# A change to a kernel

A Trainium2 kernel in Tile. Each change is traced through the code before it is run; then its result is given, and at the end why.

## The inputs

From the reference program:

~~~python
D_MODEL = 1024
BATCH = 1
SEQ = 256
DEPTH = 2
N_HEADS = 16
HEAD_DIM = D_MODEL // N_HEADS
N_KV_HEADS = 4
GROUP = N_HEADS // N_KV_HEADS
ROT_DIM = HEAD_DIM // 4
ROPE_THETA = 500000.0
WINDOW = 128
BLOCK = 128
CONV_WIDTH = D_MODEL
CONV_K = 3
D_FF = -(-8 * D_MODEL // (3 * 256)) * 256
Q_W = N_HEADS * HEAD_DIM
KV_W = N_KV_HEADS * HEAD_DIM
IN_COLS = Q_W + 2 * KV_W + 3 * CONV_WIDTH + 2 * D_MODEL
RMS_EPS = 1e-6
NEG_INF = -1e30
CHUNK = 64
N_A_LAYERS = DEPTH // 2
N_B_LAYERS = DEPTH - N_A_LAYERS
EPS = 1e-6
MA_HEADS = 8
MA_QK = 64
MA_V = D_MODEL // MA_HEADS
MA_CONV = 4
MA_QK_COLS = 2 * MA_HEADS * MA_QK
MA_PROJ = MA_QK_COLS + 2 * D_MODEL + 2 * MA_HEADS
SB_HEADS = 16
SB_DIM = D_MODEL // SB_HEADS
SB_BLOCK = 128
PEER_HEADS = 8
PEER_NKEYS = 128
PEER_EXPERTS = PEER_NKEYS * PEER_NKEYS
PEER_QDIM = 256
PEER_TOPK = 16
PEER_BLOCK = 128
_drawn_inputs = setup_inputs
def setup_inputs(seed=0):
    out = dict(first_inputs(seed))
    for name, value in second_inputs(seed + 1).items():
        if name != "x":
            out[name + "_2"] = value
    return out
def setup_inputs(seed=0):
    import zlib
    import numpy as np
    out = dict(_drawn_inputs(seed))
    spreads = {}
    factors = {'attn_sink': 8.0,
     'ada_b_2': 8.0,
     'norm_mix_g_2': 8.0,
     'norm_ffn_g_2': 8.0,
     'ma_hnorm_g_2': 8.0,
     'kv_ada_b_2': 8.0,
     'kv_norm_g_2': 8.0,
     'k_norm_g_2': 8.0,
     'sb_q_norm_g_2': 8.0}
    for name, (base, spread) in spreads.items():
        noise = np.random.default_rng([zlib.crc32(name.encode()), seed]).standard_normal(out[name].shape)
        drawn = base * np.exp(spread * noise) if base else spread * noise
        out[name] = __import__('jax').numpy.asarray(drawn.astype(out[name].dtype))
    for name, factor in factors.items():
        out[name] = (out[name] * factor).astype(out[name].dtype)
    return out
~~~

## The kernel

This version passes the check below. Parts that the changes do not touch are left out, as marked.

~~~python
from contextlib import ExitStack
import concourse.bass as bass
import concourse.tile as tile
from concourse import mybir
from concourse._compat import with_exitstack
F32 = mybir.dt.float32
BF16 = mybir.dt.bfloat16
F16 = mybir.dt.float16
F32R = mybir.dt.float32r
U32 = mybir.dt.uint32
AF = mybir.ActivationFunctionType
ALU = mybir.AluOpType
AX = mybir.AxisListType
D = 1024
S = 256
NT = 2
KD = D // 128
FF = 2816
KF = FF // 128
EPS = 1e-6
ROOT = 32.0
assert ROOT * ROOT == D
WSCALE = 32768.0
FIRST_HI, FIRST_LO = "aaaa", "vvvv"
FREE, LAST = 4, 6
TG = 32
NG = 128 // TG
AHOLD, HOLD, PACE = 24, 10, 85
NEG = -1e30
def bc(ap, shape):
    return ap.to_broadcast(shape)
class Norm:
    def __init__(self, net, gain, b=None, pool=None, twin=None):
        self.twin = twin
        self.net, self.gain, self.b = net, gain, b
        self.pool = pool or net.hp
        self.sp = net.np
    def prepare(self):
        net = self.net
        if self.b is None:
            self.a = net.np.tile([128, KD], F32, tag="gain", name="gain", bufs=2)
            net.nc.sync.dma_start(self.a, net.d[self.gain[0]][self.gain[1]])
        else:
            self.ab = self.sp.tile([128, D], F32, tag="ab", name="ab")
            net.nc.sync.dma_start(self.ab, self.gain)
        return self
    def begin(self):
        self.h = [self.pool.tile([128, KD, S], F32R, tag=n, name=n) for n in ("hhi", "hlo")]
        if self.b is not None:
            self.xa = [self.sp.tile([128, D], F32, tag=f"xa{t}", name="xa") for t in range(NT)]
        self.r = self.twin.r if self.twin else []
        self.ss = [self.net.sm.tile([128, 2], F32, tag="ss", name="ss") for t in range(NT)]
    def half(self, t, c):
        net, nc = self.net, self.net.nc
        if not hasattr(self, "h"):
            self.begin()
        s = slice(c * 512, (c + 1) * 512)
        if not self.twin:
            junk = net.np.tile([128, 512], BF16, tag="junk", name="junk")
            nc.scalar.activation(junk, net.x[t][:, s], AF.Square, accum_out=self.ss[t][:, c:c + 1])
        if not self.twin and c == 0:
            nc.vector.tensor_scalar(self.ss[t][:, 0:1], self.ss[t][:, 0:1], D * EPS, None, op0=ALU.add)
        if self.b is not None:
            nc.vector.tensor_tensor(self.xa[t][:, s], net.x[t][:, s], self.ab[:, s], op=ALU.mult)
    def finish(self, t, buf=None):
# ... lines 66 to 77 left out
        ps = [pool.tile([128, 4, 128], F32, tag=tag, name="tpx") for _ in range(2)]
# ... lines 79 to 91 left out
    def all(self):
        for t in range(NT):
            for c in range(2):
                self.half(t, c)
            self.finish(t, self.net.np.tile([128, D], F32, tag=("ab", "xa1")[t], name="xr") if self.b is None else None)
        return self.h
class Net:
    def __init__(self, ctx, tc, d):
        self.tc, self.nc, self.d = tc, tc.nc, d
        self.bg, self.calls, self.done, self.hold = [], 0, 0, 0
        self.gate, self.ahead = None, 0
        P = lambda name, bufs, **k: ctx.enter_context(tc.tile_pool(name=name, bufs=bufs, **k))
        self.const = P("const", 1)
        self.dram = P("dram", 1, space=bass.MemoryType.DRAM)
        self.np = P("np", 1)
        self.wraw = P("wraw", 4)
# ... lines 108 to 116 left out
        self.ident = self.const.tile([128, 128], F32, name="ident")
        self.x, self.early = [], []
        for t in range(NT):
            x = self.const.tile([128, D], F32, name=f"x{t}")
# ... lines 121 to 129 left out
        self.iota8 = self.const.tile([128, 16, 8], F16, name="iota8")
        self.iota4 = self.const.tile([128, 128, 4], F16, name="iota4")
        self.eps = self.const.tile([128, 1], F32, name="eps")
        nc.vector.memset(self.eps, EPS)
    def load_iota(self):
        nc, d = self.nc, self.d
        with self.tc.tile_pool(name="iota_f", bufs=1) as p:
            t = p.tile([128, 128], F32, name="iota_f")
            nc.sync.dma_start(t, d["c_iota"])
            nc.vector.tensor_copy(self.iota4, bc(t[:, :, None], [128, 128, 4]))
            nc.vector.tensor_copy(self.iota8, bc(t[:, 0:16, None], [128, 16, 8]))
    def scratch(self, ctx, name):
        self.scr = ctx.enter_context(self.tc.tile_pool(name=f"scr_{name}", bufs=2))
    def load(self, src):
        raw = self.wraw.tile([128, 1024], F32, tag="raw", name="raw")
        self.last_dma = self.nc.sync.dma_start(raw, src)
        return raw
    def split_w(self, src, lo_eng=None):
        nc = self.nc
        raw = self.early.pop(0) if self.early else self.load(src)
        hi = self.whi.tile([128, 1024], F32R, tag="hi", name="whi")
        lo = self.wlo.tile([128, 1024], F32R, tag="lo", name="wlo")
# ... lines 152 to 157 left out
        self.last_lo = lo_eng.tensor_tensor(lo, raw, hi.bitcast(F32), op=ALU.subtract)
        return hi, lo
    def mm3(self, out, lhs, rhs, start, stop):
        nc = self.nc
        nc.tensor.matmul(out, lhsT=lhs[0], rhs=rhs[0], start=start, stop=False)
        nc.tensor.matmul(out, lhsT=lhs[0], rhs=rhs[1], start=False, stop=False)
        return nc.tensor.matmul(out, lhsT=lhs[1], rhs=rhs[0], start=False, stop=stop)
    def mm3_pair(self, outs, lhss, rhss, start, stop):
        for i, (a, b) in enumerate(((0, 0), (0, 1), (1, 0))):
            for out, lhs, rhs in zip(outs, lhss, rhss):
                self.nc.tensor.matmul(out, lhsT=lhs[a], rhs=rhs[b], start=start and i == 0, stop=stop and i == 2)
    def pop(self):
        self.done += 1
        with self.tc.issue_after(self.last_dma.ins):
            self.bg.pop(0)()
    def tick(self):
        self.hold -= 1
        if self.hold >= 0:
            return
        self.calls += 1
        while self.bg and self.done * PACE < self.calls * 48:
            self.pop()
    def form_b(self, wsrc, act, nk=KD, bufs=None):
        w = self.split_w(wsrc)
        self.tick()
        out = self.ps.tile([128, S], F32, tag="mm", name="mmB")
        for k in range(nk):
            self.mm3(out, [v[:, k * 128:(k + 1) * 128] for v in w], [v[:, k, :] for v in act],
                     k == 0, k == nk - 1)
        return out
    def form_a(self, wsrcs, act, evac, n=512):
        ws = [self.split_w(s) for s in wsrcs]
        nk = 2 * len(ws)
        for t in range(NT):
            out = self.ps.tile([128, n], F32, tag="mm", name="mmA")
            for k in range(nk):
                w = ws[k // 2]
                c = (k % 2) * n
                self.mm3(out, [v[:, k, t * 128:(t + 1) * 128] for v in act], [v[:, c:c + n] for v in w],
                         k == 0, k == nk - 1)
            evac(t, out)
    def form_a_stream(self, wsrcs, act, evac, n=512):
        nk = 2 * len(wsrcs)
        outs = [self.ps.tile([128, n], F32, tag="mm", name="mmA") for _ in range(NT)]
        tail = len(wsrcs) - 4
        def mm(j, w, t):
            for kk in range(2):
                k = 2 * j + kk
                self.mm3(outs[t], [v[:, k, t * 128:(t + 1) * 128] for v in act],
                         [v[:, kk * n:kk * n + n] for v in w], k == 0, k == nk - 1)
# ... lines 208 to 218 left out
    def rstd(self, ss, n, scale):
        nc = self.nc
        r = self.sm.tile([128, n], F32, tag="rstd", name="rstd")
        nc.scalar.activation(r, ss, AF.Sqrt, bias=self.eps, scale=scale)
        nc.vector.reciprocal(r, r)
        return r
    def rstd2(self, ss):
        nc = self.nc
        r = self.sm.tile([128, 1], F32, tag="rstd1", name="rstd1", bufs=4)
        root = nc.scalar.activation(r, ss[:, 1:2], AF.Sqrt, bias=ss[:, 0:1])
        nc.vector.reciprocal(r, r)
        return r, root.ins
    def row(self, name, l, dst):
        src = self.d[name]
        n = dst.shape[-1]
        self.nc.sync.dma_start(dst, bass.AP(tensor=src.tensor, offset=src.offset + l * n, ap=[[0, 128], [1, n]]))
    def transpose_split(self, src, hi, lo, t, n=KD, scale=None):
        nc = self.nc
        for g in range(0, n, 4):
            p = self.pt.tile([128, 4, 128], F32, tag="tp", name="tps")
            m = min(4, n - g)
            for j in range(m):
                nc.tensor.transpose(p[:, j, :], src[:, (g + j) * 128:(g + j + 1) * 128], self.ident)
            oh, ol = hi[:, g:g + m, t * 128:(t + 1) * 128], lo[:, g:g + m, t * 128:(t + 1) * 128]
            nc.scalar.copy(oh, p[:, :m])
            nc.vector.tensor_tensor(ol, p[:, :m], oh.bitcast(F32), op=ALU.subtract)
    def post_norm_add(self, wsrcs, act, gname, nxt):
        nc, tc = self.nc, self.tc
        gb = self.scr.tile([128, D], F32, tag="gb", name="gb", bufs=1)
# ... lines 248 to 250 left out
        f = [self.scr.tile([128, D], F32, tag="f", name="f") for _ in range(NT)]
        ss = [self.sm.tile([128, 2], F32, tag="ss2", name="ss2") for _ in range(NT)]
        def evac(c):
            def go(t, out):
                s = slice(c * 512, (c + 1) * 512)
                junk = self.np.tile([128, 512], BF16, tag="junk", name="junk")
# ... lines 257 to 270 left out
            return go
        n = len(wsrcs) // 2
        for c in range(2):
            (self.form_a if n <= 4 else self.form_a_stream)(wsrcs[c * n:(c + 1) * n], act, evac(c))
        self.hold = HOLD
    def vec(self, name, l, n, pool, tag):
        t = pool.tile([128, n], F32, tag=tag, name=tag)
        self.nc.sync.dma_start(t, self.d[name][l])
        return t
    def first_layer(self, l, norm, nxt, setup=None):
        with ExitStack() as ctx:
            self._first_layer(ctx, l, norm, nxt, setup)
    def _first_layer(self, ctx, l, norm, nxt, setup):
        nc, tc, d = self.nc, self.tc, self.d
        self.scratch(ctx, f"f{l}")
        A = ctx.enter_context(tc.tile_pool(name=f"fa{l}", bufs=1))
        c2 = ctx.enter_context(ExitStack())
        A2 = c2.enter_context(tc.tile_pool(name=f"fmid{l}", bufs=1))
        B2 = c2.enter_context(tc.tile_pool(name=f"fmidb{l}", bufs=2))
        c1 = c2.enter_context(ExitStack())
        A1 = c1.enter_context(tc.tile_pool(name=f"fattn{l}", bufs=1))
        B = c1.enter_context(tc.tile_pool(name=f"fattnb{l}", bufs=2))
        h = norm.h
        qk = [A1.tile([128, 20, 64], F32, name=f"qk{t}") for t in range(NT)]
        vt = [[A1.tile([128, 4, 64], F32R, name=f"{n}{t}") for n in ("vthi", "vtlo")] for t in range(NT)]
        def ev_q(c):
            def go(t, out):
                nc.scalar.activation(qk[t][:, 8 * c:8 * c + 8, :], out, AF.Copy, scale=0.125)
            return go
        def ev_kv(t, out):
            nc.scalar.copy(qk[t][:, 16:20, :], out[:, 0:256])
            nc.scalar.copy(vt[t][0], out[:, 256:512])
            nc.vector.tensor_tensor(vt[t][1], out[:, 256:512], vt[t][0].bitcast(F32), op=ALU.subtract)
# ... lines 304 to 306 left out
        self.rope = A1.tile([128, NT, 2, 8], F32, name="rope")
        nc.sync.dma_start(self.rope, d["c_rope"])
        self.band = A1.tile([128, NT, S], F32, name="band")
        nc.sync.dma_start(self.band, d["c_band"])
        cw = self.vec("conv_w", l, 3 * KD, A, "cw")
        sink = A.tile([128, 16], F32, name="sink")
# ... lines 313 to 315 left out
        qT = [A1.tile([128, KD, S], F32R, name=n) for n in ("qThi", "qTlo")]
        kT = [A1.tile([128, 4, S], F32R, name=n) for n in ("kThi", "kTlo")]
        for t in range(NT):
# ... lines 319 to 321 left out
            r = [B.tile([128, 256], F32, tag="e", name=f"r{i}", bufs=6)[:, 0:160].rearrange("p (a b) -> p a b", b=8)
# ... lines 323 to 329 left out
            kd = B.tile([128, 4, 2, 64], F32, tag="pThi", name="kd", bufs=1)
            for i in range(2):
                nc.vector.tensor_copy(kd[:, :, i, :], qk[t][:, 16:20, :])
            for g in range(3):
                p = self.pt.tile([128, 4, 128], F32, tag="tp", name="tpq")
# ... lines 335 to 341 left out
        oT = [A2.tile([128, KD, S], F32R, name=n) for n in ("oThi", "oTlo")]
        def scores(t, g):
            mx = self.sm.tile([128, 4], F32, tag="mx", name="mx")
            nm = self.sm.tile([128, 4], F32, tag="nm", name="nm")
            sk = self.sm.tile([128, 4], F32, tag="sk", name="sk")
            dn = self.sm.tile([128, 4], F32, tag="dn", name="dn")
            scs = []
            sc2 = [self.pa.tile([128, 2, S], F32, tag="sc", name="sc") for j in range(2)]
# ... lines 350 to 354 left out
            for i in range(4):
                e = B.tile([128, S], F32, tag="e", name="e", bufs=6)
# ... lines 357 to 364 left out
        def values(t, g, nm, sk, dn, scs):
# ... lines 366 to 372 left out
            po = self.pa.tile([128, 2, 2, 128], F32, tag="sc", name="po")[0:64]
            for j in range(2):
                p = self.pt.tile([128, 2, 2, 128], F32, tag="tp", name="tpp")
# ... lines 376 to 378 left out
                pT = [B.tile([128, 2, 2, 128], F32R, tag=n, name=n, bufs=1) for n in ("pThi", "pTlo")]
# ... lines 380 to 389 left out
        pend = {}
        for i in range(len(todo) + 1):
            if i < len(todo):
                pend[i] = scores(*todo[i])
            if i:
                t, g = todo[i - 1]
                values(t, g, *pend.pop(i - 1))
        cv = [A2.tile([128, KD, S], F32R, name=n) for n in ("cvhi", "cvlo")]
        wb = d["w_gates"]
        def split(dst, c, src):
            nc.scalar.copy(dst[0][:, c, :], src)
            nc.vector.tensor_tensor(dst[1][:, c, :], src, dst[0][:, c, :].bitcast(F32), op=ALU.subtract)
        self.hold = AHOLD
        for c in range(KD):
            pcc = self.form_b(wb[l, 8 + c], h)
            cc = B2.tile([128, S], F32, tag="cc", name="cc")
            nc.scalar.copy(cc, pcc)
            pcx = self.form_b(wb[l, 16 + c], h)
            u = B2.tile([128, S + 2], F32, tag="u", name="u")
# ... lines 409 to 412 left out
            cn = B2.tile([128, S], F32, tag="cn", name="cn")
# ... lines 414 to 420 left out
        AM = c2.enter_context(tc.tile_pool(name=f"fmix{l}", bufs=1))
        mix = [AM.tile([128, KD, S], F32R, name=n) for n in ("mixhi", "mixlo")]
        for c in range(KD):
            y = []
            for i in range(2):
                pg = self.form_b(wb[l, 24 + 8 * i + c], h)
                th = B2.tile([128, S], F32, tag="th", name="th")
                nc.scalar.activation(th, pg, AF.Sigmoid)
                py = self.form_b(d[("w_ap", "w_cp")[i]][l, c], (oT, cv)[i])
                m = B2.tile([128, S], F32, tag=f"m{i}", name=f"m{i}")
# ... lines 431 to 437 left out
        F_ = ctx.enter_context(tc.tile_pool(name=f"ff{l}", bufs=1))
        BF = ctx.enter_context(tc.tile_pool(name=f"ffb{l}", bufs=2))
        h2 = ffn.h
        fT = [F_.tile([128, KF, S], F32R, name=n) for n in ("fhi", "flo")]
        sgs = [F_.tile([128, 512], F32, name=f"sg{t}") for t in range(NT)]
        def ev_gate(t, out):
            nc.scalar.activation(sgs[t], out, AF.Silu)
        def ev_up(t, out):
            nc.vector.tensor_tensor(sgs[t], sgs[t], out, op=ALU.mult)
            self.transpose_split(sgs[t], fT[0], fT[1], t, 4)
        for name, ev in (("w_gate_a", ev_gate), ("w_up_a", ev_up)):
            self.form_a([d[name][l, j] for j in range(4)], h2, ev)
        for c in range(4, KF):
            pg = self.form_b(d["w_gate"][l, c - 4], h2)
            sg = BF.tile([128, S], F32, tag="sg", name="sg")
# ... lines 453 to 457 left out
    def ada_setup(self, *tags):
        nc, d = self.nc, self.d
        cb = self.np.tile([128, D], F32, tag="xa0", name="cb")
        src = d["c"]
        nc.sync.dma_start(cb, bass.AP(tensor=src.tensor, offset=src.offset, ap=[[0, 128], [1, D]]))
        nc.scalar.activation(cb, cb, AF.Silu)
        self.csilu = cb
        self.ada_tags = tags
    def ada_vec(self, name, l, n):
        nc, d = self.nc, self.d
        col = self.const.tile([128, n], F32, name=f"ada_{name}{l}")
        bias = self.const.tile([128, n], F32, name=f"adab_{name}{l}")
        nc.sync.dma_start(bias, d[name + "_b"][l])
        def go(j):
            w = self.np.tile([128, D], F32, tag=self.ada_tags[j % len(self.ada_tags)], name="adaw")
            nc.sync.dma_start(w, d[name + "_w"][l, j])
            nc.vector.tensor_tensor_reduce(w, w, self.csilu, 1.0, 0.0, op0=ALU.mult, op1=ALU.add,
                                           accum_out=col[:, j:j + 1])
            if j % KD == KD - 1:
                s = slice(j - KD + 1, j + 1)
                nc.vector.tensor_tensor(col[:, s], col[:, s], bias[:, s], op=ALU.add)
        return col, [lambda j=j: go(j) for j in range(n)]
    def rows(self, name, items):
        nc = self.nc
        n = len(items) * KD
        cols = self.const.tile([128, n], F32, name=f"cols_{name}")
        for i, (g, scale) in enumerate(items):
# ... lines 485 to 489 left out
        p = self.pt.tile([128, 4, 128], F32, tag="tp", name="tprow")
        nc.tensor.transpose(p[0:n, 0, :], cols, self.ident)
        r = self.const.tile([n, 128], F32, name=f"rows_{name}")
        nc.scalar.copy(r, p[0:n, 0, :])
        dr = self.dram.tile([n, 128], F32, name=f"rowsd_{name}")
        nc.sync.dma_start(dr, r)
        return [bc(dr[i * KD:(i + 1) * KD, :].rearrange("a b -> (a b)")[None, :], [128, D]) for i in range(len(items))]
    def gated_x(self, t, c, out, gb, pool, nxt, tag="fg"):
        nc = self.nc
        s = slice(c * 512, (c + 1) * 512)
        f = pool.tile([128, 512], F32, tag=tag, name="fg")
        nc.vector.tensor_tensor(f, out, gb, op=ALU.mult)
        nc.vector.tensor_tensor(self.x[t][:, s], self.x[t][:, s], f, op=ALU.add)
        if nxt:
            nxt.half(t, c)
            if c == 1:
                nxt.finish(t)
    def gated_add(self, wsrcs, act, gb, nxt):
        nxt.prepare()
        for c in range(2):
            self.form_a(wsrcs[4 * c:4 * c + 4], act,
                        lambda t, out: self.gated_x(t, c, out, gb[:, c * 512:(c + 1) * 512], self.scr, nxt))
    def mlstm(self, norm, g1, nxt):
        nc, tc, d = self.nc, self.tc, self.d
        with ExitStack() as ctx:
            self.scratch(ctx, "ma")
            A = ctx.enter_context(tc.tile_pool(name="ma", bufs=1))
            B = ctx.enter_context(tc.tile_pool(name="mb", bufs=2))
            gb = A.tile([128, D], F32, name="g1b")
            nc.sync.dma_start(gb, g1)
            cw = A.tile([128, 4 * KD], F32, name="macw")
            nc.sync.dma_start(cw, d["ma_conv_w"])
            hg = A.tile([128, D], F32, name="mahg")
            self.row("ma_hnorm_g", 0, hg)
            bif = A.tile([128, 16], F32, name="mabif")
            self.row("ma_b_if", 0, bif)
            le = A.tile([128, 128], F32, name="le")
            gt = A.tile([128, 128], F32, name="gt")
            mkf = A.tile([128, 128], F32, name="mkf")
# ... lines 529 to 531 left out
            one = A.tile([128, 1], F32, name="one")
            nc.vector.memset(one, 1.0)
            h = norm.h
            va = [A.tile([128, 8, 129], F32, name=f"va{t}") for t in range(NT)]
            for t in range(NT):
                nc.vector.memset(va[t][:, :, 128:129], 1.0)
            def ev_v(c):
                def go(t, out):
                    nc.scalar.copy(va[t][:, 4 * c:4 * c + 4, 0:128], out)
                return go
            self.form_a([d["ma_w_vo"][j] for j in range(4)], h, ev_v(0))
            gates = [A.tile([128, 16], F32, name=f"gates{t}") for t in range(NT)]
            pgt = self.form_b(d["ma_w_if"], h)
            gT = A.tile([16, S], F32, name="gT")
            nc.scalar.copy(gT, pgt[0:16, :])
            pg = self.pa.tile([128, S], F32, tag="sc", name="pg")
# ... lines 548 to 553 left out
            for t in range(NT):
                f = gates[t][:, 8:16]
                e = self.sm.tile([128, 8], F32, tag="e8", name="e8")
# ... lines 557 to 559 left out
                q = A.tile([128, 8], F32, name=f"lf{t}")
                nc.vector.scalar_tensor_tensor(q, f, 0.0, e, op0=ALU.min, op1=ALU.subtract)
                lf.append(q)
            g3 = A.tile([128, 3, 8], F32, name="g3")
            pb = self.pa.tile([128, S], F32, tag="sc", name="pb")
# ... lines 565 to 568 left out
            bs = A.tile([128, 2, 8], F32, name="bs")
            beta = A.tile([8, 1], F32, name="beta")
# ... lines 571 to 575 left out
            p3 = self.pt.tile([128, 4, 128], F32, tag="tp", name="tp3")
            for j in range(3):
                nc.tensor.transpose(p3[0:8, j, :], g3[:, j, :], self.ident)
            s3 = A.tile([8, 3, 128], F32, name="s3")
            nc.vector.tensor_copy(s3, p3[0:8, 0:3, :])
            M = A.tile([8, 2, 128], F32, name="M")
            nc.vector.tensor_tensor_scan(M[:, 0, :], s3[:, 0, :], s3[:, 0, :], 0.0, op0=ALU.max, op1=ALU.max)
            in1 = A.tile([8, 1], F32, name="in1")
# ... lines 584 to 586 left out
            Md = self.dram.tile([8, 2, 128], F32, name="Md")
            nc.sync.dma_start(Md, M)
            Mb = A.tile([128, 8, 2, 128], F32, name="Mb")
            Mm = A.tile([128, 8, 2, 128], F32, name="Mm")
# ... lines 591 to 595 left out
            em = A.tile([128, 2, 8], F32, name="em")
            p4 = self.pt.tile([128, 4, 128], F32, tag="tp", name="tp4")
# ... lines 598 to 601 left out
            qk = [A.tile([128, S], F32, name=f"qkT{c}") for c in range(KD)]
            for c in (0, 4, 1, 5, 2, 6, 3, 7):
                p = self.form_b(d["ma_w_qk"][c], h)
                u = B.tile([128, S + 3], F32, tag="mu", name="mu")
                nc.vector.memset(u[:, 0:3], 0.0)
                nc.scalar.copy(u[:, 3:S + 3], p)
                cn = B.tile([128, S], F32, tag="mcn", name="mcn")
# ... lines 609 to 613 left out
            og = [A.tile([128, D], F32, name=f"og{t}") for t in range(NT)]
            def ev_o(c):
                def go(t, out):
                    s = slice(c * 512, (c + 1) * 512)
                    nc.scalar.activation(og[t][:, s], out, AF.Sigmoid)
                    n_ = num[t][:, 4 * c:4 * c + 4, 0:128]
                    ogv = og[t][:, s].rearrange("p (a b) -> p a b", a=4)
                    nc.vector.tensor_tensor(ogv, ogv, n_, op=ALU.mult)
                    yh, yl = [v[:, 4 * c:4 * c + 4, :] for v in y]
                    self.transpose_split(og[t][:, s], yh, yl, t, 4)
                return go
            self.form_a([d["ma_w_vo"][4 + j] for j in range(4)], h, ev_v(1))
            num = [A.tile([128, 8, 129], F32, name=f"num{t}") for t in range(NT)]
            ss = [A.tile([128, 8], F32, name=f"mss{t}") for t in range(NT)]
            def head(hh):
                r0, c = 64 * (hh % 2), hh // 2
                e = B.tile([128, 3, 128], F32, tag="me", name="me", bufs=4)
                for j, g, m in ((0, 0, Mm[:, hh, 0]), (1, 2, Mb[:, hh, 1]), (2, 1, Mm[:, hh, 1])):
                    nc.scalar.activation(e[:, j, :], m, AF.Exp, bias=g3[:, g, hh:hh + 1], scale=-1.0)
                psx = self.pa.tile([128, 3, 128], F32, tag="sc", name="mps")
# ... lines 634 to 638 left out
                po = self.pt.tile([128, 2, 129], F32, tag="tp", name="mpo")
# ... lines 640 to 642 left out
                for t in range(NT):
                    nc.vector.tensor_copy(num[t][:, hh, :], po[:, t, :])
                    jk = B.tile([128, 128], F32, tag="mjk", name="mjk")
# ... lines 646 to 648 left out
            y = [A.tile([128, KD, S], F32R, name=n) for n in ("myhi", "mylo")]
            for t in range(NT):
                r = self.sm.tile([128, 8], F32, tag="r8", name="r8")
                r2 = self.sm.tile([128, 8], F32, tag="r82", name="r82")
# ... lines 653 to 666 left out
    def shared_kv_sb(self, norm, norm_q, g1, nxt):
        nc, tc, d = self.nc, self.tc, self.d
        with ExitStack() as ctx:
            self.scratch(ctx, "sa")
            A = ctx.enter_context(tc.tile_pool(name="sa", bufs=1))
            B = ctx.enter_context(tc.tile_pool(name="sb", bufs=2))
            gb = A.tile([128, D], F32, name="sg1b")
            nc.sync.dma_start(gb, g1)
            ng = A.tile([128, 2, 64], F32, name="sbng")
            for i, n in enumerate(("sb_q_norm_g", "k_norm_g")):
                self.row(n, 0, ng[:, i, :])
            mk = A.tile([128, 3, 128], BF16, name="smk")
            idb = A.tile([128, 128], BF16, name="idb")
            mkf = A.tile([128, 3, 128], F32, name="smkf")
            tri = A.tile([128, 128], F32R, name="stri")
            neg = A.tile([128, 128], F32, name="sneg")
# ... lines 683 to 688 left out
            vz = [A.tile([128, 16, 2, 64], F32, name=f"svz{t}") for t in range(NT)]
            for t in range(NT):
                nc.gpsimd.memset(vz[t], 0.0)
            hT = [A.tile([128, KD, S], F32, name=n) for n in ("sqT", "skT")]
            def proj_tile(xs, t, which, c):
                x = xs[t][:, 8 * c:8 * c + 8, :]
                jk = B.tile([128, 8, 64], F32, tag="sjk", name="sjk", bufs=1)
                nc.scalar.activation(jk, x, AF.Square)
                ss = self.sm.tile([128, 8], F32, tag="s16", name="s16")
# ... lines 698 to 703 left out
                p = self.pt.tile([128, 4, 128], F32, tag="tp", name="tps")
# ... lines 705 to 707 left out
            xq = [A.tile([128, 16, 64], F32, name=f"sxq{t}") for t in range(NT)]
            xk = [A.tile([128, 16, 64], F32, name=f"sxk{t}") for t in range(NT)]
            def ev_qk(xs, which, c):
                def go(t, out):
                    nc.scalar.copy(xs[t][:, 8 * c:8 * c + 8, :], out)
                    proj_tile(xs, t, which, c)
                return go
            def ev_v(c):
                def go(t, out):
                    o = out.rearrange("p (a b d) -> p a b d", a=4, b=2)
                    for i in range(2):
                        nc.scalar.copy(vz[t][:, 8 * c + i:8 * c + 8:2, i, :], o[:, :, i, :])
                return go
# ... lines 721 to 727 left out
            oT = [A.tile([128, KD, S], F32R, name=n) for n in ("sohi", "solo")]
            tc.keep_in_program_order(nc.scalar.preload_act_table_set("natural_log_exp_and_others"))
            def logits(hh):
                r0, c = 64 * (hh % 2), hh // 2
                q, k = hT[0][r0:r0 + 64, c, :], hT[1][r0:r0 + 64, c, :]
                z = self.pt.tile([128, 3, 128], F32, tag="tp", name="sz")
# ... lines 734 to 736 left out
                e = B.tile([128, 3, 128], F32, tag="se", name="se", bufs=3)
# ... lines 738 to 741 left out
                eh = B.tile([128, 3, 128], F32R, tag="seh", name="seh", bufs=2)
                el = B.tile([128, 3, 128], F32R, tag="sel", name="sel", bufs=2)
# ... lines 744 to 746 left out
            def values(hh, z, e, eh, el, po):
                nc.tensor.matmul(z[:, 1, :], lhsT=neg, rhs=e[:, 2, :], start=False, stop=False, skip_group_check=True)
                nc.tensor.matmul(z, lhsT=tri, rhs=eh, start=False, stop=False, skip_group_check=True)
                nc.tensor.matmul(z, lhsT=tri, rhs=el, start=False, stop=True, skip_group_check=True)
                w = B.tile([128, 3, 128], F32, tag="sw", name="sw", bufs=3)
                last = nc.scalar.activation(w, z, AF.Exp)
                v = [vz[t][:, hh].rearrange("p a b -> p (a b)") for t in range(NT)]
                nc.tensor.matmul(po, lhsT=v[0], rhs=w[:, 0:2, :], start=(hh % 2 == 0), stop=False)
                nc.tensor.matmul(po[:, 128:256], lhsT=v[1], rhs=w[:, 2, :], start=False, stop=(hh % 2 == 1))
                return last
            nxt.prepare()
            acc, ws = [], {}
            def mix(t, j, cs=(0, 1)):
                if not acc:
                    acc.extend([self.ps.tile([128, 512], F32, tag="mm", name="acc") for _ in range(2)] for _ in range(NT))
                if t == 0 and j not in ws:
                    ws[j] = [self.split_w(d["sb_w_out"][4 * c + j]) for c in range(2)]
                for c in cs:
                    for k in range(2):
                        self.mm3(acc[t][c], [v[:, 2 * j + k, t * 128:(t + 1) * 128] for v in oT],
                                 [v[:, k * 512:(k + 1) * 512] for v in ws[j][c]], (j, k) == (0, 0), (j, k) == (3, 1))
# ... lines 768 to 771 left out
            for hh in range(16 + 2):
# ... lines 773 to 775 left out
                if g >= 0:
                    if g % 2 == 0:
                        po = self.pa.tile([128, S], F32, tag="sc", name="spo")
                    last = values(g, *pend.pop(g), po)
                    if g % 2:
                        self.split_act(oT, g // 2, po)
                for go in todo.pop(hh, []):
                    go()
            for hh in sorted(todo):
                for go in todo[hh]:
                    go()
            with tc.issue_after(last.ins):
                nc.scalar.preload_act_table_set("sqrt_and_others")
            for c in range(2):
# ... lines 790 to 795 left out
    def split_act(self, dst, c, src):
        nc = self.nc
        nc.scalar.copy(dst[0][:, c, :], src)
        nc.vector.tensor_tensor(dst[1][:, c, :], src, dst[0][:, c, :].bitcast(F32), op=ALU.subtract)
    def peer(self, l, norm, g2, nxt, shift, out=None):
        nc, tc, d = self.nc, self.tc, self.d
        N1, NA, FIN, GATE, TAIL = 64, 98, 58, 110, 4
        LAG = 128 - NA
        G0, G1 = 32, 90
        with ExitStack() as ctx:
            P = lambda c, name, bufs=1: c.enter_context(tc.tile_pool(name=f"{name}{l}", bufs=bufs))
            h = norm.h
            EA = P(ctx, "pea")
            slots = EA.tile([128, 4, S], F16, name="slots")
            gidx = EA.tile([128, TG], U32, name="gidx")
            dots = EA.tile([128, TG], F32, name="dots")
            gw = EA.tile([TG, 2, 128], F32, name="gw")
            gP = EA.tile([128, 3, TG], BF16, name="gP")
            wI, wP = slots[:, 0:2], slots[:, 2:4]
            AP1 = P(ctx, "pact")
            act1 = AP1.tile([128, N1, S], F32, name="act1")
# ... lines 817 to 819 left out
            def up(c, dst, lo_eng=None):
                w = self.split_w(d["peer_u"][l, c], lo_eng=lo_eng)
                p = self.pa.tile([128, S - TG], F32, tag="sc", name="pA")
                for k in range(KD):
                    mm = self.mm3(p, [v[:, k * 128:(k + 1) * 128] for v in w], [v[:, k, TG:S] for v in h],
                                  k == 0, k == KD - 1)
                return mm, nc.scalar.activation(dst[:, TG:S], p, AF.Gelu)
            def gather_setup():
                xg = self.np.tile([128, D], F32, tag="xa1", name="xg")
                nc.sync.dma_start(xg, shift)
                fg = self.wraw.tile([128, D], F32, tag="raw", name="fg")
                for g in range(NG):
                    nc.sync.dma_start(fg[g * TG:(g + 1) * TG, :], norm.xa[0][0:TG, :])
                nc.vector.tensor_tensor(xg, xg, fg, op=ALU.add)
                return xg
            def gather_places():
                e = gw[:, 0].rearrange("p (a b) -> p a b", a=8)
                nc.vector.scalar_tensor_tensor(e, pks[0][0:TG, 0], 128.0, pks[0][0:TG, 1], op0=ALU.mult, op1=ALU.add)
                eu = self.np.tile([128, 256], U32, tag="junk", name="eu")[0:TG, 0:128]
                nc.vector.tensor_scalar(eu, gw[:, 0], float(l * 16384), None, op0=ALU.add)
                for g in range(NG):
                    nc.sync.dma_start(gidx[g * TG:(g + 1) * TG, :], eu[:, g * TG:(g + 1) * TG])
            def gather(j):
                r = self.wraw.tile([128, D], F32, tag="raw", name="ug")
                nc.gpsimd.indirect_dma_start(out=r, out_offset=None, in_=d["peer_u_rows"],
                                             in_offset=bass.IndirectOffsetOnAxis(ap=gidx[:, j:j + 1], axis=0))
                return r
            def dot(j, r):
                nc.vector.tensor_tensor_reduce(r, r, xg, 1.0, 0.0, op0=ALU.mult, op1=ALU.add,
                                               accum_out=dots[:, j:j + 1])
            def gather_end():
                for g in range(NG):
                    nc.sync.dma_start(gw[:, 0, g * TG:(g + 1) * TG], dots[g * TG:(g + 1) * TG, :])
                nc.scalar.activation(gw[:, 0], gw[:, 0], AF.Gelu)
                nc.vector.tensor_tensor(gw[:, 0], gw[:, 0], gw[:, 1], op=ALU.mult)
                p = self.pt.tile([128, TG], F32, tag="tp", name="tpg")
                nc.tensor.transpose(p, gw[:, 0], self.ident[0:TG, 0:TG])
                r = dots
                nc.scalar.copy(r, p)
                for j in range(3):
                    nc.vector.tensor_copy(gP[:, j], r)
                    if j < 2:
                        nc.vector.tensor_tensor(r, r, gP[:, j], op=ALU.subtract)
            def spare(full=False):
                self.calls += 1
                if self.bg and (self.calls % 2 or full):
                    self.pop()
            steps, ends, pks = self.route(rctx, l, sc, wI, wP)
            took = 0
            got = {}
            turn = {}
            for j in range(TG):
                turn.setdefault(G0 + j * (G1 - G0) // TG, []).append(j)
            def gathers(c):
                if c == G0 - 4:
                    assert pks
                    gather_places()
                for j in turn.get(c, ()):
                    got[j] = gather(j)
                for j in turn.get(c - 2, ()):
                    dot(j, got.pop(j))
                if c == G1 + 2:
                    assert not got
                    gather_end()
            for c in range(64):
                mark = up(c, act1[:, c, :], nc.gpsimd if c % 3 == 0 else nc.vector)
                if c % 3:
                    with tc.issue_after(self.last_lo.ins):
                        while took < 1.7 * (c + 1):
                            took += next(steps, 1000)
                if c == 4:
                    xg = gather_setup()
                gathers(c)
                if c > FIN and self.bg:
                    if c == FIN + 1:
                        with tc.issue_after(self.last_dma.ins):
                            self.ada_setup("ab")
                    spare()
                if c == FIN:
                    with tc.issue_after(mark[0].ins), tc.issue_after(mark[1].ins):
                        for end in ends:
                            end()
                    nc.vector.tensor_copy(gw[:, 1].rearrange("p (a b) -> p a b", a=8), pks[0][0:TG, 2])
            assert next(steps, None) is None
            rctx.close()
            mid = ExitStack()
            B = P(mid, "peb", 2)
            act2 = P(mid, "pact2").tile([128, NA - N1, S], F32, name="act2")
            def row(c):
                c = c % NA
                return act1[:, c, :] if c < N1 else act2[:, c - N1, :]
            def weigh(hf, t0):
                pg = self.pt.tile([128, 64, 8], F32, tag="tp", name="pG")
                own = t0 < TG
                dt = BF16 if own else F16
                parts = [gP[:, j] for j in range(3)] if own else [wP[:, j] for j in range(2)]
                e2 = B.tile([128, 2, 128, 4], dt, tag="e2", name="e2")
                e0 = B.tile([128, 2, 64, 4], dt, tag="e0", name="e0")
                tg = lambda a, n: bc(a.rearrange("p (g t) -> p g t", t=4)[:, :, None, :], [128, 2, n, 4])
                i1, i2 = [wI[:, j, t0:t0 + 8] for j in range(2)]
                nc.vector.tensor_tensor(e2, bc(self.iota4[:, None], [128, 2, 128, 4]), tg(i2, 128), op=ALU.is_equal)
                nc.vector.tensor_tensor(e0, bc(self.iota4[:, None, hf * 64:hf * 64 + 64], [128, 2, 64, 4]), tg(i1, 64),
                                        op=ALU.is_equal)
                for g in range(2):
                    e1 = [B.tile([128, 2, 64, 4], dt, tag="e1", name="e1", bufs=2) for _ in parts[::2]]
                    u = slice(t0 + 4 * g, t0 + 4 * g + 4)
                    if own:
                        for j, p in enumerate(parts):
                            nc.vector.tensor_tensor(e1[j // 2][:, j % 2], e0[:, g], bc(p[:, None, u], [128, 64, 4]),
                                                    op=ALU.mult)
                    else:
                        nc.vector.tensor_tensor(e1[0], bc(e0[:, g:g + 1], [128, 2, 64, 4]),
                                                bc(wP[:, :, None, u], [128, 2, 64, 4]), op=ALU.mult)
                    for t in range(4):
                        for j in range(len(parts)):
                            nc.tensor.matmul(pg[:, :, 4 * g + t], lhsT=e2[:, g, :, t], rhs=e1[j // 2][:, j % 2, :, t],
                                             start=(j == 0), stop=(j == len(parts) - 1))
                rows = [(i, (hf * 64 + i) % NA) for i in range(64)]
                cuts = [0] + [i for i in range(1, 64) if rows[i][1] in (0, N1)] + [64]
                for i0, i1 in zip(cuts, cuts[1:]):
                    r0 = rows[i0][1]
                    tl, r0 = (act1, r0) if r0 < N1 else (act2, r0 - N1)
                    v = tl[:, r0:r0 + i1 - i0, t0:t0 + 8]
                    if own:
                        nc.scalar.activation(v, pg[:, i0:i1, :], AF.Copy, scale=1.0 / WSCALE)
                    else:
                        nc.vector.scalar_tensor_tensor(v, pg[:, i0:i1, :], 1.0 / WSCALE, v, op0=ALU.mult, op1=ALU.mult)
            acc = []
            def down(c):
                if not acc:
                    acc.extend([self.ps.tile([128, 512], F32, tag="mm", name="acc") for _ in range(2)] for _ in range(NT))
                if c < 128 - TAIL // 2:
                    gh, gl = wr[:, 0, c % 2, :], wr[:, 1, c % 2, :]
                else:
                    w2 = C.tile([128, 2, S], F32R, tag="wr2", name="wr2")
# ... lines 955 to 958 left out
                def mm(t, j):
                    ts_ = slice(t * 128, (t + 1) * 128)
                    self.mm3(acc[t][j], (gh[:, ts_], gl[:, ts_]), [y[:, j * 512:(j + 1) * 512] for y in v],
                             c == 0, c == 127)
                if c >= 128 - TAIL:
                    return mm
                for t in range(NT):
                    for j in range(2):
                        mm(t, j)
            done = 0
            for c in range(64, NA):
                up(c, row(c), nc.vector)
                gathers(c)
                while done < 32 and done * (NA - 65) < (c - 63) * 32:
                    weigh(0, (8 * done + TG) % S)
                    done += 1
            wr = self.np.tile([128, 2, 2, S], F32R, tag="xa1", name="wr")
            for c in range(LAG):
                down(c)
                up(NA + c, row(NA + c), nc.vector)
                spare(True)
            done = 0
            for c in range(LAG, 64):
                down(c)
                while done < 32 and done * (63 - LAG) < (c - LAG + 1) * 32:
                    weigh(1, 8 * done)
                    done += 1
            for c in range(64, 128 - TAIL):
                down(c)
                spare(2 * len(self.bg) > GATE - c)
                if c == NA - 1:
                    mid.close()
                    C = P(ctx, "pec", 2)
                if c == GATE:
# ... lines 993 to 995 left out
                    gb = [C.tile([128, 512], F32, tag="g2b", name="g2b") for _ in range(2)]
# ... lines 997 to 1007 left out
    def top16(self, todo):
        nc = self.nc
        for s, v, idx, s2 in todo:
            nc.vector.max(v[:, 0:8], s)
        for s, v, idx, s2 in todo:
            nc.vector.max_index(idx[:, 0:8], v[:, 0:8], s)
        for s, v, idx, s2 in todo:
            nc.vector.match_replace(s2, v[:, 0:8], s, -3.0e38)
        for s, v, idx, s2 in todo:
            nc.vector.max(v[:, 8:16], s2)
        for s, v, idx, s2 in todo:
            nc.vector.max_index(idx[:, 8:16], v[:, 8:16], s2)
    def scores(self, ctx, l, h):
        nc, tc, d = self.nc, self.tc, self.d
        A = ctx.enter_context(tc.tile_pool(name=f"ra{l}", bufs=1))
        sc = [A.tile([128, 16, 128], F32, name=f"sc{t}") for t in range(NT)]
        with ExitStack() as c1:
            B = c1.enter_context(tc.tile_pool(name=f"rq{l}", bufs=1))
            sk = B.tile([128, 256], F32, name="sk")
            nc.sync.dma_start(sk, d["peer_sk"][l])
            q4 = B.tile([128, 4, S], F32, name="q4")
            def ev_q(t, out):
                q = B.tile([128, 512], F32, tag="qt", name="qt", bufs=2)
                nc.scalar.copy(q, out)
                p = self.pt.tile([128, 4, 128], F32, tag="tp", name="tpq")
                for j in range(4):
                    nc.tensor.transpose(p[:, j, :], q[:, j * 128:(j + 1) * 128], self.ident)
                nc.scalar.copy(q4[:, :, t * 128:(t + 1) * 128], p)
            self.form_a([d["peer_wq_a"][l, j] for j in range(4)], h, ev_q)
            for g in range(4):
                qs = [q4[:, j, :] for j in range(4)] if g == 0 else []
                for c in range(4 * g - 4, 4 * g) if g else ():
                    p = self.form_b(d["peer_wq"][l, c], h)
                    q = B.tile([128, S], F32, tag="q", name="q", bufs=6)
                    nc.scalar.copy(q, p)
                    qs.append(q)
                for t in range(NT):
                    ps = self.pa.tile([128, 4, 128], F32, tag="sc", name="pss")
# ... lines 1046 to 1050 left out
    def route(self, ctx, l, sc, wI, wP):
        nc, tc, d = self.nc, self.tc, self.d
        B = ctx.enter_context(tc.tile_pool(name=f"rb{l}", bufs=1))
        def start(t):
            v = B.tile([128, 8, 2, 16], F32, tag="v", name="v")
            iu = B.tile([128, 8, 2, 16], U32, tag="iu", name="iu")
            for c in range(8):
                self.top16([(sc[t][:, 2 * c + i, :], v[:, c, i, :], iu[:, c, i, :],
                             B.tile([128, 128], F32, tag=f"sa{i}", name="sa")) for i in range(2)])
                yield 2.0
            fi = B.tile([128, 2, 16, 8], F16, tag="fi", name="fi")
            nc.vector.tensor_copy(fi.rearrange("p i k h -> p h i k"), iu)
            gv = B.tile([128, 8, 16], F32, tag="gv", name="gv")
            pu = B.tile([128, 8, 16], U32, tag="pu", name="pu")
            for hh in range(0, 8, 2):
                todo = []
                for i in range(2):
                    cand = B.tile([128, 16, 16], F32, tag=f"ca{i}", name="cand")
                    nc.vector.tensor_tensor(cand, bc(v[:, hh + i, 0, :, None], [128, 16, 16]),
                                            bc(v[:, hh + i, 1, None, :], [128, 16, 16]), op=ALU.add)
                    todo.append((cand.rearrange("p a b -> p (a b)"), gv[:, hh + i, :], pu[:, hh + i, :],
                                 B.tile([128, 256], F32, tag=f"sb{i}", name="sb")))
                self.top16(todo)
                yield 4.0
            ab = B.tile([128, 2, 8, 16], U32, tag="ab", name="ab")
            nc.vector.tensor_scalar(ab[:, 0], pu, 4, None, op0=ALU.logical_shift_right)
            nc.vector.tensor_scalar(ab[:, 1], pu, 15, None, op0=ALU.bitwise_and)
            af = B.tile([128, 2, 16, 8], F16, tag="af", name="af")
            nc.vector.tensor_copy(af.rearrange("p i s h -> p i h s"), ab)
            pk = B.tile([128, 3, 8, 16], F32, tag="pk", name="pk", bufs=2)
            for i in range(2):
                oh = B.tile([128, 16, 16, 8], F16, tag="oh", name="oh")
# ... lines 1083 to 1093 left out
        def end(t, pk):
            w = pk[:, 2]
            nc.scalar.activation(w, w, AF.Exp)
            sm = self.sm.tile([128, 8], F32, tag="r8", name="gsum")
# ... lines 1098 to 1101 left out
            p = self.pt.tile([128, 4, 128], F32, tag="tp", name="tpr")
# ... lines 1103 to 1106 left out
            r = B.tile([128, 128], F32, tag="wr", name="wr")
# ... lines 1108 to 1114 left out
def layout(inp):
# ... lines 1116 to 1118 left out
    def tile_b(w):
        L, K, N = w.shape
        return np.ascontiguousarray(w.reshape(L, K // 128, 128, N // 128, 128).transpose(0, 3, 2, 1, 4)
                                    .reshape(L, N // 128, 128, K))
    def tile_a(w):
        L, K, N = w.shape
        return np.ascontiguousarray(w.reshape(L, K // 256, 2, 128, N // 512, 512).transpose(0, 4, 1, 3, 2, 5)
                                    .reshape(L, (N // 512) * (K // 256), 128, 1024))
    def fm(v):
        return np.ascontiguousarray(np.moveaxis(v.reshape(v.shape[:-1] + (v.shape[-1] // 128, 128)), -1, -2))
    cat["c_ident"] = np.eye(128, dtype=np.float32)
    cat["x"] = f("x").reshape(S, D)
    if "w_in" in inp:
# ... lines 1132 to 1147 left out
        L = cw.shape[0]
# ... lines 1149 to 1189 left out
    if "peer_u_2" in inp:
# ... lines 1191 to 1194 left out
        L = sk.shape[0]
# ... lines 1196 to 1203 left out
def body(ctx, tc, d, out):
# ... lines 1205 to 1223 left out
        def __init__(self, i, col, o):
            super().__init__(net, None, b=col[:, o:o + KD])
            self.i = i
        def prepare(self):
            self.gain = row(self.i)
            return super().prepare()
    made = []
    def row(i):
        if i >= len(made):
            if i < 5:
                assert not net.bg, len(net.bg)
                a = ada[0]
                items = [(gm[0], a[:, 8:16]), (None, a[:, 16:24]), (gf[0], a[:, 32:40]), (None, a[:, 40:48]),
                         (None, a[:, 24:32])]
            else:
                a = ada[1]
                items = [(net.gk, kv[:, 8:16]), (gm[1], a[:, 8:16]), (None, a[:, 16:24]), (gf[1], a[:, 32:40]),
                         (None, a[:, 40:48]), (None, a[:, 24:32])]
            made.extend(net.rows(f"{i}", items))
        return made[i]
    net.first_layer(0, norms[0], norms[1], setup)
    kv = ada.pop(1)
    norms += [Late(0, ada[0], 0), Late(2, ada[0], 24), Late(5, kv, 0), Late(8, ada[1], 24)]
    net.first_layer(1, norms[1], norms[2])
# ... lines 1248 to 1250 left out
    net.peer(0, norms[3], lambda: row(3), norms[4], row(4))
    assert not net.bg
    net.shared_kv_sb(norms[4], (row(6), ada[1][:, 0:KD]), row(7), norms[5])
    net.peer(1, norms[5], lambda: row(9), None, row(10), out)
def kernel(**inputs):
# ... lines 1256 to 1261 left out
    for name, a in cat.items():
        arrays[f"in_{name}"] = a
        aps[name] = nc.dram_tensor(f"in_{name}", a.shape, mybir.dt.from_np(a.dtype), kind="ExternalInput").ap()
    out = nc.dram_tensor("out_0_dram", (S, D), F32, kind="ExternalOutput").ap()
    with tile.TileContext(nc) as tc:
        body(tc, aps, out)
    r = run_bass_kernel_spmd(nc, [arrays], core_ids=[0])
    return np.asarray(r.results[0]["out_0_dram"]).reshape(1, S, D)
~~~

## The check

Each version is built for the chip and then run in the instruction-level simulator with its race detector on. The run must end, and the outputs must be finite and agree with the reference within bounds. A version can fail by a data race, a semaphore race, a deadlock, NaN or inf, wrong values, a read of memory that it has not written, or a refusal by the build. The simulator fills memory that was never written with NaN and refuses most reads of bytes that still belong to an earlier tile. Tile gives a tile its slot at its first write; tiles of one tag take their slots in the order in which the code first writes them, while other ready work may be reordered; a deadlock over slots is found when the kernel is built.

## Change 1, to the kernel above

~~~diff
--- before.py
+++ after.py
@@ -801,7 +801,7 @@
         nc, tc, d = self.nc, self.tc, self.d
         N1, NA, FIN, GATE, TAIL = 64, 98, 58, 110, 4
         LAG = 128 - NA
-        G0, G1 = 32, 90
+        G0, G1 = 32, 88
         with ExitStack() as ctx:
             P = lambda c, name, bufs=1: c.enter_context(tc.tile_pool(name=f"{name}{l}", bufs=bufs))
             h = norm.h
@@ -824,10 +824,13 @@
                     mm = self.mm3(p, [v[:, k * 128:(k + 1) * 128] for v in w], [v[:, k, TG:S] for v in h],
                                   k == 0, k == KD - 1)
                 return mm, nc.scalar.activation(dst[:, TG:S], p, AF.Gelu)
+            xd = [self.dram.tile([128, D], F32, name=f"xd{t}{l}") for t in range(NT)]
             def gather_setup():
                 xg = self.np.tile([128, D], F32, tag="xa1", name="xg")
                 nc.sync.dma_start(xg, shift)
-                fg = self.wraw.tile([128, D], F32, tag="raw", name="fg")
+                for t in range(NT):
+                    nc.sync.dma_start(xd[t], self.x[t])
+                fg = self.x[0]
                 for g in range(NG):
                     nc.sync.dma_start(fg[g * TG:(g + 1) * TG, :], norm.xa[0][0:TG, :])
                 nc.vector.tensor_tensor(xg, xg, fg, op=ALU.add)
@@ -840,7 +843,7 @@
                 for g in range(NG):
                     nc.sync.dma_start(gidx[g * TG:(g + 1) * TG, :], eu[:, g * TG:(g + 1) * TG])
             def gather(j):
-                r = self.wraw.tile([128, D], F32, tag="raw", name="ug")
+                r = self.x[j % 2]
                 nc.gpsimd.indirect_dma_start(out=r, out_offset=None, in_=d["peer_u_rows"],
                                              in_offset=bass.IndirectOffsetOnAxis(ap=gidx[:, j:j + 1], axis=0))
                 return r
@@ -874,10 +877,12 @@
                 if c == G0 - 4:
                     assert pks
                     gather_places()
+                for j in turn.get(c - 3, ()):
+                    with tc.issue_after(self.last_lo.ins):
+                        dot(j, got.pop(j))
                 for j in turn.get(c, ()):
+                    assert len(got) < 2
                     got[j] = gather(j)
-                for j in turn.get(c - 2, ()):
-                    dot(j, got.pop(j))
                 if c == G1 + 2:
                     assert not got
                     gather_end()
@@ -969,7 +974,7 @@
             for c in range(64, NA):
                 up(c, row(c), nc.vector)
                 gathers(c)
-                while done < 32 and done * (NA - 65) < (c - 63) * 32:
+                while done < 32 and done * (NA - 65) < (c - 63) * 32 and (done < (S - TG) // 8 or c >= NA - 3):
                     weigh(0, (8 * done + TG) % S)
                     done += 1
             wr = self.np.tile([128, 2, 2, S], F32R, tag="xa1", name="wr")
@@ -989,6 +994,8 @@
                 if c == NA - 1:
                     mid.close()
                     C = P(ctx, "pec", 2)
+                    for t in range(NT):
+                        nc.sync.dma_start(self.x[t], xd[t])
                 if c == GATE:
                     tc.keep_in_program_order(nc.scalar.preload_act_table_set("sqrt_and_others"))
                     if nxt:
~~~

### Trace

1. The hunks, in order.
 - `G1` goes from 90 to 88. It spaces the gathers in `turn` and fixes the `gather_end` trip.
 - `xd`: two DRAM tiles [128, 1024] F32 per `peer` call. `gather_setup` stores `self.x[t]` there, and `fg` becomes `self.x[0]` instead of a `raw` slot.
 - `gather(j)` writes `self.x[j % 2]` instead of a `raw` slot.
 - `gathers`: dots move from `c - 2` to `c - 3`, ahead of the gathers, under `issue_after(self.last_lo.ins)`. An assert on `got` is added.
 - The weigh loop holds `done >= 28` until c >= 95.
 - At c == 97 of the down loop, `xd[t]` is loaded back into `self.x[t]`.

2. The gather schedule. `turn` maps j to 32 + (j * 56) // 32. The first values are j=0:32, 1:33, 2:35, 3:37, 4:39, 5:40, 6:42, 7:44. In the middle, j=16 gives 60 and j=17 gives 61. Last, j=30 gives 84 and j=31 gives 86. Every j lies in 32..86, so `gathers` meets each one: trips 0..63 in the first loop, 64..97 in the second.

3. Can `assert len(got) < 2` fire, or can a gather overwrite a row before its dot?
 - c=32: `got` is empty, j=0 goes to x[0]. c=33: `got` has {0}, j=1 goes to x[1].
 - c=35: dot 0 runs first, leaving {1}, then j=2 goes to x[0]. c=36: dot 1. c=37: {2}, then j=3 goes to x[1].
 - c=39: {3}, then j=4. c=40: dot 3 leaves {4}, then j=5. c=42: dot 4 leaves {5}, then j=6.
 - In general turn(j+2) - turn(j) is at least floor(3.5) = 3. So dot j is traced at or before the trip of gather j+2, and ahead of it within the trip.
 - c=86: dot 29 (turn 82) ran at 85 and `got` is {30}. j=31 goes to x[1]. Dot 30 runs at 87 and dot 31 at 89.
 `assert not got` at G1 + 2 = 90 holds. The assert and the two-buffer rotation agree with this count.

4. Is the hardware order of gather and dot covered? `dot` reads and writes `r` on VectorE, and the next indirect DMA writes the same persistent tile. No new slot is taken, so this is an ordinary write after access on one tile. Tile derives its semaphore from program order. The gather covers all 128 partitions and 1024 columns, so the dot reads no stale part of x. Its `accum_out=dots[:, j:j + 1]` is unchanged.

5. `gather_setup` at c=4. For t = 0, 1 it issues `dma_start(xd[t], self.x[t])`. Four DMAs then write partitions 0..31, 32..63, 64..95 and 96..127 of x[0] from `norm.xa[0][0:TG, :]`. The DMA page of the Trainium skill says two DMAs on one queue are not ordered in completion, so could the overwrite reach x[0] before the save has read it? Both name the same tile, one reading and one writing, so the tracked dependency puts a completion wait between them. The four writes fill all of `fg` before the add reads it. x[1] is saved before gather 1 at c=33 under the same rule.

6. Does anything read the true x between c=4 and the restore?
 - `up` reads weights and `h`. `weigh` reads wI, wP, gP, the iota and, for columns that are not own, the act rows that it scales. `route` receives sc, wI and wP, and `end` receives t and `pk`.
 - The background `go` of `ada_vec` uses `w`, `csilu`, `col` and `bias`. `ada_setup` reads `d["c"]`.
 - `norm.half` reads x, but for this norm it ran before `peer`, since `norm.h` and `norm.xa` exist. The printed reader in this phase's tail is `gated_x`, or code in the omitted tail. Part of `down`, `route` and the GATE block is left out and is not guessed at. On the printed lines the first use of x as a residual belongs to `gated_x`, after GATE = 110.

7. The restore at c == NA - 1 = 97 in `range(64, 124)`. The trip exists and comes 13 trips before GATE. Its source was written at c=4 in the same `peer` call, so no unwritten DRAM is read. Both sides are F32 and a plain copy keeps every bit. The destination's last users, dots 30 and 31 at c=87 and 89 of the earlier loop, are traced before it. The DRAM round trip relies on tracking of a DRAM pool tile, the mechanism of `dr` and `Md`, which are stored and read back. The restore also runs for l=1, where `out` needs x.

8. Names and slots of `xd`. Names are xd00, xd10, xd01 and xd11, all distinct. The pool has bufs=1, so would an inferred shared tag block the second tile? `qk` and `x` take distinct names in one-buffer pools without a tag and live together, and the shape here is the same: a formatted name per t. No slot is shared. SBUF growth is zero.

9. Operand legality. DRAM to SBUF and SBUF to DRAM plain copies on `nc.sync` use 128 partitions with 4096-byte rows. The indirect DMA stays on gpsimd with an SBUF F32 destination of the former shape. The dot's inputs both start at partition 0, so no quadrant mismatch arises.

10. `issue_after(self.last_lo.ins)` around the dot. `up(c)` precedes `gathers(c)`, so `last_lo` is from this trip. For c % 3 == 0 in the first loop it is a gpsimd instruction, and the VectorE dot gets no edge; it is a pacing edge only, since data order comes from step 4. Otherwise dot follows `last_lo` on VectorE. Can that close a cycle? `last_lo` needs its raw load and a `lo` slot freed by earlier matmuls. Those rest on earlier traced work, never on this dot. No dot reads or holds a raw slot any more. No cycle.

11. Weigh gating. `done` advances while done * 33 < (c - 63) * 32.
 - c=64: done 0 only (0 < 32). c=90: limit 864, so done reaches 27. c=91: limit 896 admits 27 * 33 = 891, so done becomes 28.
 - c=92..94: the new clause `done < 28 or c >= 95` stops it.
 - c=95: limit 1024 and 31 * 33 = 1023, so 28, 29, 30 and 31 all run with t0 = 0, 8, 16, 24.
 All 32 finish before `down(0)`. These own columns read `gP`, written by `gather_end` at c=90. Own columns of act rows 0..63 are written there before `down` reads them. The second half's loop is unchanged.

12. `gather_end` at 90 uses one `tp` tile and `dots` after dot 31 at 89, so the reuse of `dots` as `r` comes after the row DMAs by tracked dependency. `wr` takes tag `xa1` after the second loop, when `xg` has had its last reader at c=89.

13. Weighing. No certain or possible fault emerged. The riskiest new access is using the residual x as gather storage. It is closed by `dma_start(xd[t], self.x[t])` before the first overwrite and by the restore at c == NA - 1, ahead of GATE. What remains is an unseen reader of x in an omitted line. The forecast is a pass.

Verdict before the run: it passes the check (chance of passing: 86 in 100).

### Result

The version passed the check.

## Why change 1 passed

A near version read memory that it had not written, or went out of bounds:

~~~text
RuntimeError: Attempt to read data for sbuf tensor gP_11707 (id: 1662) accessed memory that's potentially conflicting with
  - fg_11660 (line 500, id: 1655)
~~~

From that version to this one:

~~~diff
--- before.py
+++ after.py
@@ -802,5 +802,5 @@
         N1, NA, FIN, GATE, TAIL = 64, 98, 58, 110, 4
         LAG = 128 - NA
-        G0, G1 = 32, 91
+        G0, G1 = 32, 88
         with ExitStack() as ctx:
             P = lambda c, name, bufs=1: c.enter_context(tc.tile_pool(name=f"{name}{l}", bufs=bufs))
@@ -884,5 +884,5 @@
                     assert len(got) < 2
                     got[j] = gather(j)
-                if c == G1 + 3:
+                if c == G1 + 2:
                     assert not got
                     gather_end()
@@ -975,5 +975,5 @@
                 up(c, row(c), nc.vector)
                 gathers(c)
-                while done < 32 and done * (NA - 65) < (c - 63) * 32:
+                while done < 32 and done * (NA - 65) < (c - 63) * 32 and (done < (S - TG) // 8 or c >= NA - 3):
                     weigh(0, (8 * done + TG) % S)
                     done += 1
~~~

Data order rests on program order: each `weigh` call with `own = t0 < TG` must be traced after `gather_end()`, whose `nc.vector.tensor_copy(gP[:, j], r)` first writes `gP`. That is a rule of the code.

The near version broke it. It had `G1 = 91` and `c == G1 + 3`, so `gather_end` ran at c=94. Its weigh loop tested only `done * (NA - 65) < (c - 63) * 32`. At c=92, 28 * 33 = 924 < 928, so `weigh(0, 0)` ran. At c=93, 29 * 33 = 957 < 960, so `weigh(0, 8)` ran. Both read `gP` before its write. The message names `gP_11707` against `fg_11660`, an earlier tile whose bytes `gP` occupied. That `fg` is the one in `gated_x`: its line 500 is the `pool.tile` call with `name="fg"` there, counting the printed kernel with its left-out lines.

Here `G1 = 88` with `c == G1 + 2` puts `gather_end` at c=90. The new clause `c >= NA - 3` holds the own groups until c=95. Either change alone restores the traced order, c=90 before 92 or c=94 before 95; neither alone was run. In the passing kernel before the change, `gather_end` fell at c=92, where `gathers(c)` precedes the weigh loop in the same trip.

Keeping gathers in `self.x` holds because `xd` is written before the first overwrite and read back at `c == NA - 1`.

The trace in hindsight. The forecast was right. Step 11 decided it: it placed the `gP` write at c=90 and the four own groups at c=95. Its figures recount correctly, as do the `turn` values and dot trips of steps 2 and 3. Step 13 ranked the borrowed `x` as riskiest, while the near run failed at `gP`, which step 11 had closed. Step 6 rested on left-out parts of `down`, `route` and the GATE block for the claim that nothing reads `x` before the restore; the pass settles that doubt for the simulator's values. It also settles the step 8 doubt about the `xd` slots and the step 10 doubt about a cycle at build. The chip was not run.

To carry over. When a change moves the trip that produces a tile, compute the first consumer trip from its pacing inequality and compare the two, including their order inside a shared trip.
